# A change to a kernel

A Trainium2 kernel in raw Bass. Each change is traced through the code before it is run; then its result is given, and at the end why.

## The inputs

From the reference program:

~~~python
D_MODEL = 1024
BATCH = 1
SEQ = 256
DEPTH = 1
CTX_LEN = 256
GRID_W = 64
D_MIX = D_MODEL
RW_WIDTH = D_MIX // 2
RW_HEAD = 64
RW_HEADS = RW_WIDTH // RW_HEAD
DECAY_LORA = 64
AAA_LORA = 64
MLA_WIDTH = D_MIX - RW_WIDTH
MLA_HEADS = 8
QK_NOPE = 64
QK_ROPE = 32
QK_DIM = QK_NOPE + QK_ROPE
V_HEAD = MLA_WIDTH // MLA_HEADS
Q_LORA = 384
KV_LORA = 256
AXIS_DIM = QK_ROPE // 2
ROPE_THETA = 10000.0
Q_BLOCK = 128
NORM_EPS = 1e-6
LNX_EPS = 64e-5
ATTN_SCALE = QK_DIM ** -0.5
N_SHIFT = 3 * RW_WIDTH + 2 * DECAY_LORA + 2 * AAA_LORA
MLA_LAT = Q_LORA + KV_LORA + QK_ROPE
D_IN = N_SHIFT + RW_WIDTH + MLA_LAT + MLA_WIDTH
SPLITS = (N_SHIFT, N_SHIFT + RW_WIDTH, N_SHIFT + RW_WIDTH + MLA_LAT)
DEPTH_2 = 2
CHUNK = 64
N_META = 16
N_HEADS = 8
N_KV_HEADS = 2
HEAD_DIM = 128
KV_GROUP = N_HEADS // N_KV_HEADS
ATTN_WIDTH = N_HEADS * HEAD_DIM
IDX_HEADS = 8
IDX_DIM = 64
TOPK_MAX = 256
Q_BLOCK_2 = 64
RNN_WIDTH = D_MODEL
RNN_BLOCKS = 8
RNN_BLOCK_DIM = RNN_WIDTH // RNN_BLOCKS
def setup_inputs(seed=0):
    out = dict(first_inputs(seed))
    for name, value in second_inputs(seed + 1).items():
        if name != "x":
            out[name + "_2"] = value
    return out
def setup_inputs(seed=0):
    import zlib
    import numpy as np
    out = dict(_drawn_inputs(seed))
    spreads = {}
    factors = {'rw_w2': 7.85,
     'rw_a0': 3.393,
     'rw_kk': 3.256,
     'rw_ka': 3.158,
     'rw_lnx_g': 2.97,
     'rw_lnx_b': 4.525,
     'mla_q_norm_g': 8.0,
     'mla_kv_norm_g': 5.397,
     'mix_norm_g_2': 2.793,
     'q_norm_g_2': 8.0,
     'k_norm_g_2': 8.0,
     'rnn_ba_2': 8.0,
     'rnn_bx_2': 8.0,
     'conv_dw_b_2': 4.258,
     'conv_ln_g_2': 6.856,
     'conv_ln_b_2': 6.216,
     'ffn_norm_g_2': 4.344}
    for name, (base, spread) in spreads.items():
        noise = np.random.default_rng([zlib.crc32(name.encode()), seed]).standard_normal(out[name].shape)
        drawn = base * np.exp(spread * noise) if base else spread * noise
        out[name] = jnp.asarray(drawn.astype(out[name].dtype))
    for name, factor in factors.items():
        out[name] = (out[name] * factor).astype(out[name].dtype)
    return out
~~~

## The kernel

This version passes the check below. Parts that the changes do not touch are left out, as marked.

~~~python
from contextlib import ExitStack
import numpy as np
import concourse.bass as bass
from concourse import mybir
F32 = mybir.dt.float32
ALU = mybir.AluOpType
ACT = mybir.ActivationFunctionType
AX_X = mybir.AxisListType.X
P = 128
D = 1024
KD = D // P
TX = 256
T1 = 2 * TX
# ... lines 14 to 17 left out
CH = 64
NCH = T1 // CH
# ... lines 20 to 26 left out
LAYERS = 2
# ... lines 28 to 34 left out
QI_M, KI_M, WI_M, Q_M, K_M, V_M, XR_M, CV_M, GA_M, YG_M, GT_M, END_M = (
    0, 4, 5, 6, 14, 16, 19, 27, 43, 59, 67, 91)
QT = [(0, META), (META, P), (META + P, P)]
# ... lines 38 to 44 stand in the diff
          ("rk", 4), ("lnx_g", 4), ("lnx_b", 4), ("q_g", 3), ("kv_g", 2), ("final_g", 8)]
# ... lines 46 to 56 left out
def over(ap, n):
    return ap.unsqueeze(1).broadcast_to((ap.shape[0], n, ap.shape[1]))
def along(ap, n):
    return ap.unsqueeze(2).broadcast_to((ap.shape[0], ap.shape[1], n))
def build(nc, x_h, const0_h, const1_h, const2_h, param1_h, param2_h, meta_h, w1_h, w2_h, out_h):
    with ExitStack() as ctx:
        def sb(name, shape):
            return ctx.enter_context(nc.sbuf_tensor(name, shape, F32))
        def sem(name):
            return ctx.enter_context(nc.semaphore(name))
        PS = ctx.enter_context(nc.psum_tensor("PS", [P, 8, 512], F32))
        ring = sb("ring", [P, RING, SLOT])
        c0 = sb("c0", [P, total(CONST0)])
        cst = sb("cst", [P, max(total(CONST1), total(CONST2))])
        par = sb("par", [P, total(PARAM1)])
# ... lines 72 to 81 left out
        def cut(base, *shape):
            n = int(np.prod(shape))
            assert base + n <= ARENA, (base, n)
            return shaped(arena[:, base:base + n], *shape)
        def small(base, *shape):
            n = int(np.prod(shape))
            assert base + n <= 256, (base, n)
            return shaped(smalls[:, base:base + n], *shape)
        def const(buffer, spec, name, *shape):
            at, n = place(spec, name)
            return shaped(buffer[:, at:at + n], *(shape or (n,)))
# ... lines 93 to 100 stand in the diff
        kk_g, ka, rk = const(par, PARAM1, "kk"), const(par, PARAM1, "ka"), const(par, PARAM1, "rk")
        lnx_g, lnx_b = const(par, PARAM1, "lnx_g"), const(par, PARAM1, "lnx_b")
        mq_g, mkv_g, final_g = (const(par, PARAM1, n) for n in ("q_g", "kv_g", "final_g"))
        XT = cut(0, KD, T1)
# ... lines 105 to 111 left out
        SH = cut(8448, 14, T1)
        BON = cut(8448 + 12 * T1, 4, TX)
        KDS = cut(15616, 4, TX)
        BKF = cut(16640, 2, 4, NCH, 2, CH)
        ARF = cut(24832, 2, 4, NCH, 2, CH)
        YF = cut(8448, 2, 4, T1)
        DECAYS, GATES = (cut(20736, 4, T1), cut(28928, 4, T1)), (cut(22784, 4, T1), cut(30976, 4, T1))
        TA, TB, TC = (cut(33024 + i * 2048, 4, T1) for i in range(3))
# ... lines 120 to 137 stand in the diff
        q2 = [{n: const(par2[:, l, :], PARAM2, n) for n, _ in PARAM2} for l in range(LAYERS)]
        conv_w = [const(par2[:, l, :], PARAM2, "conv_w", KD, 4) for l in range(LAYERS)]
        dw_w = [const(par2[:, l, :], PARAM2, "dw_w", KD, 31) for l in range(LAYERS)]
# ... lines 141 to 180 left out
        mq_made, mq_kept, mk_made, mk_kept, mv_made, mv_kept = (
            sem("mq_made"), sem("mq_kept"), sem("mk_made"), sem("mk_kept"), sem("mv_made"), sem("mv_kept"))
        swap_made, roped = sem("swap_made"), sem("roped")
        ms_made, ms_max, ms_exp, mp_ready, mpt_made, mpt_kept, mo_made, mo_kept = (
            sem("ms_made"), sem("ms_max"), sem("ms_exp"), sem("mp_ready"), sem("mpt_made"),
            sem("mpt_kept"), sem("mo_made"), sem("mo_kept"))
        shifted, tanh_ready, lora_made, gates_ready, logs_ready, exps_ready, dir_ready = (
            sem("shifted"), sem("tanh_ready"), sem("lora_made"), sem("gates_ready"),
            sem("logs_ready"), sem("exps_ready"), sem("dir_ready"))
        kk_sq, kk_sums, kk_var, kk_root = sem("kk_sq"), sem("kk_sums"), sem("kk_var"), sem("kk_root")
# ... lines 191 to 203 stand in the diff
        fn_sq, fn_sums, fn_root = sem("fn_sq"), sem("fn_sums"), sem("fn_root")
# ... lines 205 to 208 left out
        def halves(h):
            return slice(64 * h, 64 * h + 64)
# ... lines 211 to 249 left out
        consts2_in, params2_in, block1_over = sem("consts2_in"), sem("params2_in"), sem("block1_over")
        out_in = sem("out_in")
        LAYER_COUNTS = dict(
            made=END_M, kept=END_M, sq=2 * KD, sums=2, root=2, normed=2 * KD, iswap=1, iswap2=1, iroped=2, logits=4,
            relu=4, relu_used=4, u4=1, lam_exp=1, lam_one=1, lam_ln=1, coef=1, decays=1, sq_in=1, b_root=1, rnn_over=1,
            qk_sq=1, qk_sums=3, qk_read=3, qk_root=1, qk_normed=1, swapped=3, swap_used=3, scores=6, max=6, exp=6,
            prob=6, pt_made=6, pt_kept=6, o_made=8, o_kept=8, conv_sum_in=1, conv_sum=1, conv_cent=1, conv_sq=1,
# ... lines 257 to 263 stand in the diff
            return shaped(ring[:, slot_of(l, n) % RING, :], *shape)
# ... lines 265 to 282 left out
                        sp.wait_ge(L["made"], B["made"] + tile + 2 * (i - first) + 2)
                for one, tile in ((KW_S, Q_M), (V_S, XR_M), (GA_S, YG_M)):
                    if i == one:
                        sp.wait_ge(L["made"], B["made"] + tile)
# ... lines 287 to 300 left out
        def tensor_layers(pe, l):
            mm = nc.tensor.matmul
            B, NW = BASE[l], slice(0, T2)
            NQ = slice(first_token(l), T2)
# ... lines 305 to 403 left out
            R = rounds(l)
            each = 12 // len(R)
# ... lines 406 to 492 left out
        def scalar_layers(act, l):
# ... lines 494 to 496 left out
            NQ = slice(Q0, T2)
# ... lines 498 to 574 left out
            R = rounds(l)
            each = 2 * (12 // len(R))
# ... lines 577 to 617 left out
        def vector_layers(dve, l):
# ... lines 619 to 623 left out
            NQ = slice(Q0, T2)
# ... lines 625 to 693 left out
            for b in range(3):
# ... lines 695 to 697 left out
                to = Qb[:, 4 * b:4 * b + 4, NQ] if b < 2 else Kb
# ... lines 699 to 746 left out
            R = rounds(l)
            each = 156 // len(R)
# ... lines 749 to 767 left out
        def vector_branches(dve, l):
# ... lines 769 to 772 left out
            NQ = slice(first_token(l), T2)
            for i in range(32):
# ... lines 775 to 783 left out
                made = PS[:, i % 4, NQ]
# ... lines 785 to 804 left out
# ... lines 805 to 1023 stand in the diff
            sp.dma_start(par[:, 0:total(PARAM1)], param1_h).then_inc(params_in, 16)
            sp.dma_start(c0[:, :], const0_h).then_inc(consts_in, 16)
            for n in range(N1):
# ... lines 1027 to 1050 stand in the diff
                    sp.dma_start(XT, x_h).then_inc(x_in, 16)
                if n == RING - 1:
                    sp.dma_start(cst[:, 0:total(CONST1)], const1_h).then_inc(consts1_in, 16)
                    sp.dma_start(H[:, :, 0:META], meta_h).then_inc(consts2_in, 16)
                    for l in range(LAYERS):
                        sp.dma_start(par2[:, l, :], param2_h[l]).then_inc(params2_in, 16)
            sp.wait_ge(pn_var, 1)
            sp.dma_start(cst[:, 0:total(CONST2)], const2_h).then_inc(consts2_in, 16)
            sync_layers(sp)
        @block.tensor
        def _(pe):
# ... lines 1062 to 1182 left out
            pe.wait_ge(mo_kept, 8)
# ... lines 1184 to 1191 stand in the diff
                last = mm(PS[:, c, 0:TX], blk, KDS[:, c, :], start=True, stop=True)
            last.then_inc(bon_sums, 1)
            pe.wait_ge(pn_in, 1)
            for c in range(4):
                last = mm(PS[:, 4 + c, 0:TX], blk, YF[:, 0, c, TX:T1], start=True, stop=True)
# ... lines 1197 to 1226 left out
        def _(act):
# ... lines 1228 to 1292 left out
            for d in range(2):
                if d == 1:
# ... lines 1295 to 1304 left out
                    last.then_inc(gates_ready, 1)
                    nc.scalar.drain()
                    act.wait_ge(pool_keys, 2)
                act.wait_ge(logs_ready, d + 1)
                inclusive = (TC, TB)[d]
# ... lines 1310 to 1318 stand in the diff
                act.wait_ge(x1_kept, k + 1)
                a(SQ1[:, k, 0:TX], XT[:, k, TX:T1], ACT.Square).then_inc(fn_sq, 1)
# ... lines 1321 to 1325 left out
        def _(pool):
            g = nc.gpsimd
            pool.wait_ge(dir_ready, 1)
            for d in range(2):
# ... lines 1330 to 1338 left out
                if d == 0:
# ... lines 1340 to 1342 left out
                    g.drain()
                    g.tensor_tensor(GATES[0], GATES[0], SH[:, 4:8, :], ALU.mult)
                    g.drain()
                    g.tensor_copy(KDS, GATES[0][:, :, TX:T1])
                    g.drain()
                    for h in range(2):
                        o = halves(h)
# ... lines 1350 to 1359 stand in the diff
            g.tensor_tensor(KDS, KDS, SH[:, 0:4, TX:T1], ALU.mult)
            g.drain()
# ... lines 1362 to 1368 stand in the diff
            tt, ts, stt = v.tensor_tensor, v.tensor_scalar, v.scalar_tensor_tensor
            dr = v.drain
# ... lines 1371 to 1399 left out
            for i in range(14):
                dve.wait_ge(tile_kept, WIN + i + 1)
                ts(SH[:, i, :], USH[:, i, :], C0[:, i:i + 1], None, ALU.mult)
                for e in range(2):
                    dr()
                    to = SH[:, i, :].rearrange("p (b t) -> p b t", b=2)[:, :, 1 - e:TX - e]
# ... lines 1406 to 1440 left out
            for i in range(4):
                q, part = QM[r, 2 * i:2 * i + 2, :], MT1[r, i % 2, :].rearrange("p (h t) -> p h t", h=2)
# ... lines 1443 to 1464 left out
            for d in range(2):
# ... lines 1466 to 1489 left out
                end = CH - 1 if d == 0 else 0
# ... lines 1491 to 1500 left out
                for s in range(2):
# ... lines 1502 to 1512 stand in the diff
            tt(BON, PS[:, 0:4, 0:TX], SH[:, 8:12, TX:T1], ALU.mult)
            dve.wait_ge(pn_mean, 1)
            stt(y, PS[:, 4:8, 0:TX], -1.0 / CH, y, ALU.mult, ALU.add)
# ... lines 1516 to 1538 left out
def layout_constants():
    i = np.arange(P)
    r64 = i % 64
    def swap(width):
        m = np.zeros((P, P), np.float32)
        half = width // 2
# ... lines 1545 to 1557 left out
    ang = where * inv[d % 8][:, None]
# ... lines 1559 to 1565 stand in the diff
# ... lines 1566 to 1584 left out
def layout_first(v):
    par = {"norm_g": columns(v["norm_g"]), "ada_b": columns(v["ada_b"]),
# ... lines 1587 to 1599 left out
    return np.concatenate([par[n] for n, _ in PARAM1], 1), stream
def layout_layer(v, l):
    g = lambda n: v[n + "_2"][l]
    par = {"mix_g": columns(g("mix_norm_g")), "q_g": columns(g("q_norm_g")), "k_g": columns(g("k_norm_g")),
# ... lines 1604 to 1621 left out
    return np.concatenate([par[n] for n, _ in PARAM2], 1), stream
# ... lines 1623 to 1645 left out
~~~

## The check

Each version is built for the chip and then run in the instruction-level simulator with its race detector on. The run must end, and the outputs must be finite and agree with the reference within bounds. A version can fail by a data race, a semaphore race, a deadlock, NaN or inf, wrong values, a read of memory that it has not written, or a refusal by the build. The simulator fills memory that was never written with NaN and refuses most reads of bytes that still belong to an earlier tile.

## Change 1, to the kernel above

~~~diff
--- before.py
+++ after.py
@@ -38,7 +38,7 @@
 KT = [(0, P), (P, P), (2 * P, T2 - 2 * P)]
 CONST0 = [("ident", 128), ("ones", 128)]
 CONST1 = [("blk", 128), ("perm32", 32), ("mcos", TX), ("msin", TX), ("mask", 256),
-          ("lev", 384), ("restart", T1)]
+          ("lev", 768), ("restart", T1), ("eye", CH)]
 CONST2 = [("perm128", 128), ("perm64", 128), ("cosa", T2), ("sina", T2), ("cosi", T2), ("sini", T2),
           ("adm", 3 * T2)]
 PARAM1 = [("norm_g", 8), ("ada_b", 24), ("c", 16), ("mu", 28), ("w0", 8), ("a0", 8), ("kk", 4), ("ka", 4),
@@ -93,8 +93,8 @@
         ident, ones = const(c0, CONST0, "ident"), const(c0, CONST0, "ones")
         blk, perm32 = const(cst, CONST1, "blk"), const(cst, CONST1, "perm32")
         mcos, msin = const(cst, CONST1, "mcos"), const(cst, CONST1, "msin")
-        mask, lev = const(cst, CONST1, "mask", 2, 128), const(cst, CONST1, "lev", 6, CH)
-        restart = const(cst, CONST1, "restart")
+        mask, lev = const(cst, CONST1, "mask", 2, 128), const(cst, CONST1, "lev", 2, 6, CH)
+        restart, eye = const(cst, CONST1, "restart"), const(cst, CONST1, "eye")
         norm_g, ada_b = const(par, PARAM1, "norm_g"), const(par, PARAM1, "ada_b")
         c_in, mu = const(par, PARAM1, "c"), const(par, PARAM1, "mu", 2, 14)
         w0, a0 = const(par, PARAM1, "w0", 2, 4), const(par, PARAM1, "a0", 2, 4)
@@ -120,18 +120,18 @@
         QM, KM, VM = cut(24832, 8, TX), cut(26880, 8, T1), cut(30976, 4, 512)
         PTM, PM, MT1 = cut(33024, 2, 4, TX), cut(35072, 4, 512), cut(35072, 3, 512)
         LSQ, LSK = cut(28928, 3, TX), cut(29696, 2, T1)
-        BKS, ARS, BKN = cut(33024, 8, 128), cut(34048, 8, 2, CH), cut(35072, 8, 128)
-        UV, MM = cut(36096, 8, 2, CH), cut(37120, 8, 2, 2, CH)
         lent = ring[:, :, :].rearrange("p a b -> p (a b)")
         def lend(i, *shape):
             return shaped(lent[:, 512 * i:512 * i + int(np.prod(shape))], *shape)
-        XT8, XL, Z, W, Y = lend(0, 8, P), lend(2, 2, 8, P), lend(6, 8, P), lend(8, 8, P), lend(10, 8, P)
-        ST, VS = lend(12, 8, P), lend(14, 8, 2, CH)
-        RH = cut(6912, 8, CH)
+        VT, XL = lend(0, NCH, 4, CH), lend(4, 5, 2, 4, CH)
+        ZW, AS, P1 = lend(9, 2, 2, 2, 4, CH), lend(13, 2, 4, CH), lend(14, 2, 4, CH)
+        RH, BKN = lend(15, 2, 4, CH), cut(33024, 2, 2, 4, 128)
+        MKA, MRB, MRK = cut(35072, 2, 2, 4, CH), cut(36096, 2, 2, 4, CH), cut(37120, 2, 2, 4, CH)
+        ST, US, SP = cut(38144, 2, 2, 4, CH), cut(6912, 2, 4, CH), cut(7424, 2, 4, CH)
         SC, MOD, G1 = small(0, KD, 2), small(16, 24, 2), small(64, KD, 2)
         C0, KA1, PC, TOT = small(80, 14), small(96, 4), small(100, 2, 4, NCH), small(164, 4, NCH)
         EPSN = small(252, 2)
-        PCS, MNEG, MSUM, MRS = small(196, 8), small(204, 16), small(220, 16), small(236, 16)
+        MNEG, MSUM, MRS = small(204, 16), small(220, 16), small(236, 16)
         perm128, perm64 = const(cst, CONST2, "perm128"), const(cst, CONST2, "perm64")
         cosa, sina, cosi, sini = (const(cst, CONST2, n) for n in ("cosa", "sina", "cosi", "sini"))
         adm = const(cst, CONST2, "adm", 3, T2)
@@ -191,13 +191,15 @@
         pool_keys = sem("pool_keys")
         keys_ready, bon_in, bon_sums, steps_ready = (
             sem("keys_ready"), sem("bon_in"), sem("bon_sums"), sem("steps_ready"))
-        steps_over, step_done, step_go = sem("steps_over"), sem("step_done"), sem("step_go")
+        steps_over, vt_made, vt_kept = sem("steps_over"), sem("vt_made"), sem("vt_kept")
         zeroed = [sem(f"zeroed{i}") for i in range(60)]
-        STEP_NAMES = (
-            "bk_in", "v_in", "ar_in", "m_made", "t_made", "m_kept", "t_kept", "xt_made", "xt_kept", "off", "z_ready",
-            "w_made", "w_kept", "y_made", "y_kept", "zy_made", "rh_in", "rh_made", "rh_kept", "u_made", "u_kept",
-            "s_made")
-        step_sems = [dict(zip(STEP_NAMES, zeroed[d * len(STEP_NAMES):])) for d in range(2)]
+        SCAN_COUNTS = dict(
+            a_made=NCH, a_kept=NCH, b_made=NCH, b_kept=NCH, t_made=NCH, t_kept=NCH, xl_ready=5 * NCH, z_ready=6 * NCH,
+            p_made=5 * NCH, p_kept=5 * NCH, zw_made=5 * NCH, v_made=NCH, rh_made=NCH - 1, rh_kept=NCH, yv_made=NCH // 2,
+            u_made=NCH, u_kept=NCH, sv_made=NCH - 1, s_made=NCH - 1, s_kept=NCH - 1, sp_ready=NCH - 2, y_made=NCH // 2,
+            y_kept=NCH // 2)
+        SCAN = [dict(zip(SCAN_COUNTS, zeroed[d * len(SCAN_COUNTS):])) for d in range(2)]
+        SPENT = 2 * list(SCAN_COUNTS.values())
         pn_in, pn_mean, pn_sq, pn_var, pn_root, rw_ready = (
             sem("pn_in"), sem("pn_mean"), sem("pn_sq"), sem("pn_var"), sem("pn_root"), sem("rw_ready"))
         x1_made, x1_kept = sem("x1_made"), sem("x1_kept")
@@ -257,7 +259,8 @@
             conv_sq_sum=1, conv_root=1, conv_normed=1, conv_out=1, br_made=32, br_kept=32, merged=1, gate_made=FT,
             gate_kept=FT, up_made=FT, up_kept=FT, down_used=FT // 2, down_made=KD, h_added=KD)
         L = dict(zip(LAYER_COUNTS, zeroed))
-        BASE = [{name: l * n for name, n in LAYER_COUNTS.items()} for l in range(LAYERS)]
+        BASE = [{name: l * n + (SPENT[i] if i < len(SPENT) else 0) for i, (name, n) in enumerate(LAYER_COUNTS.items())}
+                for l in range(LAYERS)]
         def slot_of(l, n):
             return N1 + l * N2 + n
         def lslot(l, n, *shape):
@@ -805,219 +808,283 @@
             for f in range(KD):
                 dve.wait_ge(L["down_made"], B["down_made"] + f + 1)
                 tt(H[:, f, NQ], H[:, f, NQ], PS[:, f, NQ], ALU.add).then_inc(L["h_added"], 1)
-        def chunk_of(d, emit, s):
-            return s + 4 * emit if d == 0 else s * -1 + (4 * emit + 3)
-        def quads(d):
-            return range(4 * d, 4 * d + 4)
-        def q4(bank):
-            return bank.rearrange("p (q x) -> p q x", q=4)
-        def tensor_steps(pe):
-            mm, tr = nc.tensor.matmul, nc.tensor.transpose
-            for emit in range(2):
-                with pe.Fori(0, 4) as s:
-                    for part, d in (("products", 0), ("times", 0), ("products", 1), ("turn", 0), ("times", 1), ("turn", 1)):
-                        S, b = step_sems[d], 4 * d
-                        if part == "products":
-                            pe.wait_ge(S["bk_in"], 1)
-                            pe.wait_ge(S["ar_in"], 1)
-                            for q in quads(d):
-                                c = slice(P * (q % 4), P * (q % 4) + P)
-                                for h in range(2):
-                                    last = mm(PS[:, b + h, c], BKS[halves(h), q, :],
-                                              ARS[halves(h), q, :, :].rearrange("p s t -> p (s t)"),
-                                              start=True, stop=True)
-                            last.then_inc(S["m_made"], 1)
-                        elif part == "times":
-                            pe.wait_ge(S["v_in"], 1)
-                            for q in quads(d):
-                                c = slice(P * (q % 4), P * (q % 4) + P)
-                                tr(PS[:, b + 2, c], BKS[:, q, :], ident)
-                                last = tr(PS[:, b + 3, c], VS[:, q, :, :].rearrange("p s t -> p (s t)"), ident)
-                            last.then_inc(S["t_made"], 1)
-                        else:
-                            pe.wait_ge(S["m_kept"], 1)
-                            for q in quads(d):
-                                last = tr(PS[:, b, P * (q % 4):P * (q % 4) + P], Y[:, q, :], ident)
-                            last.then_inc(S["xt_made"], 1)
-                    for l in range(1, 6):
+        def chunk_at(d, n):
+            return n if d == 0 else (3 - n if n < 4 else 11 - n)
+        def heads(c):
+            return slice(CH * c, CH * c + CH)
+        def tensor_scan(pe):
+            mm = nc.tensor.matmul
+            each = [(q, h) for q in range(4) for h in range(2)]
+            def first_products(n, d):
+                S, c = SCAN[d], chunk_at(d, n)
+                if n:
+                    pe.wait_ge(S["p_kept"], 5 * n)
+                for q, h in each:
+                    last = mm(PS[halves(h), 4 * d, heads(q)], ARF[halves(h), d, q, c, 0, :], BKF[halves(h), d, q, c, h, :],
+                              start=True, stop=True)
+                last.then_inc(S["a_made"], 1)
+            def products(n, d):
+                S, c = SCAN[d], chunk_at(d, n)
+                w = P if n >= 4 else CH
+                if n:
+                    pe.wait_ge(S["z_ready"], 6 * n)
+                if n >= 2:
+                    pe.wait_ge(S["u_kept"], n - 1)
+                if n >= 6:
+                    pe.wait_ge(S["y_kept"], n - 5)
+                for q in range(4):
+                    for part in range(2):
+                        for h in range(2):
+                            last = mm(PS[halves(h if part == 0 else 1 - h), 4 * d + 1 + part, w * q:w * q + w],
+                                      BKF[halves(h), d, q, c, h if part == 0 else 1 - h, :],
+                                      ARF[halves(h), d, q, c, :, :].rearrange("p s t -> p (s t)")[:, 0:w],
+                                      start=True, stop=True)
+                last.then_inc(S["b_made"], 1)
+            def turn(n, d):
+                S, c = SCAN[d], chunk_at(d, n)
+                pe.wait_ge(S["b_kept"], n + 1)
+                for q in range(4):
+                    last = nc.tensor.transpose(PS[:, 4 * d + 2, P * q:P * q + P],
+                                               BKF[:, d, q, c, :, :].rearrange("p s t -> p (s t)"), ident)
+                last.then_inc(S["t_made"], 1)
+            def level(n, l, d):
+                S = SCAN[d]
+                pe.wait_ge(S["xl_ready"], 5 * n + l)
+                pe.wait_ge(S["z_ready"], 6 * n + l)
+                for q, h in each:
+                    last = mm(PS[halves(h), 4 * d, heads(q)], XL[halves(h), l - 1, d, q, :], ZW[halves(h), n % 2, d, 0, q, :],
+                              start=True, stop=True)
+                last.then_inc(S["p_made"], 1)
+            def widen(n, l, d):
+                S = SCAN[d]
+                if l == 1:
+                    pe.wait_ge(S["b_kept"], n + 1)
+                pe.wait_ge(S["p_kept"], 5 * n + l)
+                for q, h in each:
+                    w, p = ZW[halves(h), n % 2, d, 1, q, :], P1[halves(h), d, q, :]
+                    last = mm(PS[halves(h), 4 * d + 1, heads(q)], w, p, start=True, stop=True)
+                    if l < 5:
+                        last = mm(PS[halves(h), 4 * d + 1, heads(4 + q)], p, w, start=True, stop=True)
+                last.then_inc(S["zw_made"], 1)
+            def value_part(m, d):
+                S, c, par = SCAN[d], chunk_at(d, m), m % 2
+                pe.wait_ge(S["b_kept"], m + 1)
+                if m:
+                    pe.wait_ge(S["s_kept"], m)
+                for q, h in each:
+                    o = halves(1 - h)
+                    last = mm(PS[halves(h), 4 * d + 3, heads(q)], MKA[o, par, d, q, :], VT[o, c, q, :],
+                              start=q == 0, stop=m == 0 and q == 3)
+                last.then_inc(S["v_made"], 1)
+            def state_part(m, d):
+                S, c = SCAN[d], chunk_at(d, m)
+                pe.wait_ge(S["v_made"], m + 1)
+                for q, h in each:
+                    last = mm(PS[halves(h), 4 * d + 3, heads(q)], ARF[halves(h), d, q, c, 0, :],
+                              ST[halves(h), m % 2, d, q, :], start=False, stop=q == 3)
+                last.then_inc(S["rh_made"], 1)
+            def solve(m, d):
+                S, par = SCAN[d], m % 2
+                pe.wait_ge(S["t_kept"], min(m + 2, NCH))
+                if m >= 5:
+                    pe.wait_ge(S["y_kept"], m - 4)
+                pe.wait_ge(S["z_ready"], 6 * m + 6)
+                pe.wait_ge(S["rh_kept"], m + 1)
+                for q, h in each:
+                    last = mm(PS[halves(h), 4 * d + 2, heads(q)], ZW[halves(h), par, d, 0, q, :], RH[halves(h), d, q, :],
+                              start=True, stop=True)
+                last.then_inc(S["u_made"], 1)
+            def state_values(m, d):
+                S, c, par = SCAN[d], chunk_at(d, m), m % 2
+                pe.wait_ge(S["rh_kept"], m + 1)
+                pe.wait_ge(S["t_kept"], m + 1)
+                for q, h in each:
+                    o = halves(1 - h)
+                    last = mm(PS[halves(h), 4 * d + 3, heads(4 + q)], BKN[o, par, d, q, heads(h)], VT[o, c, q, :],
+                              start=q == 0, stop=False)
+                last.then_inc(S["sv_made"], 1)
+            def state_step(m, d):
+                S = SCAN[d]
+                pe.wait_ge(S["sv_made"], m + 1)
+                pe.wait_ge(S["u_kept"], m + 1)
+                for q, h in each:
+                    last = mm(PS[halves(h), 4 * d + 3, heads(4 + q)], BKN[halves(h), m % 2, d, q, heads(h)],
+                              US[halves(h), d, q, :], start=False, stop=q == 3)
+                last.then_inc(S["s_made"], 1)
+            def output_values(m, d):
+                S, c, par = SCAN[d], chunk_at(d, m), m % 2
+                pe.wait_ge(S["u_kept"], m + 1)
+                for q, h in each:
+                    o = halves(1 - h)
+                    last = mm(PS[halves(h), 4 * d + 2, heads(4 + q)], VT[o, c, q, :], MRK[o, par, d, q, :],
+                              start=q == 0, stop=False)
+                last.then_inc(S["yv_made"], 1)
+            def output(m, d):
+                S, c, par = SCAN[d], chunk_at(d, m), m % 2
+                pe.wait_ge(S["yv_made"], m - 3)
+                for q, h in each:
+                    o = halves(h)
+                    out = PS[o, 4 * d + 2, heads(4 + q)]
+                    mm(out, ST[o, par, d, q, :], ARF[o, d, q, c, 1, :], start=False, stop=False)
+                    last = mm(out, US[o, d, q, :], MRB[o, par, d, q, :], start=False, stop=q == 3)
+                last.then_inc(S["y_made"], 1)
+            for n in range(NCH + 1):
+                m = n - 1
+                if n < NCH:
+                    for d in range(2):
+                        first_products(n, d)
+                    for d in range(2):
+                        products(n, d)
+                if m >= 0:
+                    for d in range(2):
+                        value_part(m, d)
+                    for d in range(2):
+                        if m:
+                            state_part(m, d)
+                for l in range(1, 6):
+                    if n < NCH:
                         for d in range(2):
-                            S, b = step_sems[d], 4 * d
-                            pe.wait_ge(S["off"], l)
-                            pe.wait_ge(S["z_ready"], l)
-                            if l == 1:
-                                pe.wait_ge(S["xt_kept"], 1)
-                            for q in quads(d):
-                                last = mm(PS[:, b, P * (q % 4):P * (q % 4) + P], XL[:, l % 2, q, :], Z[:, q, :],
-                                          start=True, stop=True)
-                            last.then_inc(S["y_made"], 1)
-                            if l == 1:
-                                pe.wait_ge(S["t_kept"], 1)
-                            for q in quads(d):
-                                last = tr(PS[:, b + 2, P * (q % 4):P * (q % 4) + P], Z[:, q, :], ident)
-                            last.then_inc(S["w_made"], 1)
-                        for d in range(2):
-                            S, b = step_sems[d], 4 * d
-                            pe.wait_ge(S["y_kept"], l)
-                            pe.wait_ge(S["w_kept"], l)
-                            for q in quads(d):
-                                last = mm(PS[:, b + 1, P * (q % 4):P * (q % 4) + P], W[:, q, :], Y[:, q, :],
-                                          start=True, stop=True)
-                            last.then_inc(S["zy_made"], 1)
-                    for d in range(2):
-                        S, b = step_sems[d], 4 * d
-                        pe.wait_ge(S["rh_in"], 2)
-                        for q in quads(d):
-                            last = mm(PS[:, b + 3, P * (q % 4):P * (q % 4) + P], MM[:, q, 0, :, :].rearrange("p h t -> p (h t)"),
-                                      UV[:, q, :, :].rearrange("p h i -> p (h i)"), start=True, stop=True)
-                        last.then_inc(S["rh_made"], 1)
-                    for d in range(2):
-                        S, b = step_sems[d], 4 * d
-                        pe.wait_ge(S["rh_kept"], 1)
-                        pe.wait_ge(S["z_ready"], 6)
-                        for q in quads(d):
-                            last = mm(PS[:, b, CH * (q % 4):CH * (q % 4) + CH], Z[:, q, :], RH[:, q, :],
-                                      start=True, stop=True)
-                        last.then_inc(S["u_made"], 1)
-                    for d in range(2):
-                        S, b = step_sems[d], 4 * d
-                        pe.wait_ge(S["u_kept"], 1)
-                        for q in quads(d):
-                            uv = UV[:, q, :, :].rearrange("p h i -> p (h i)")
-                            last = mm(PS[:, b + 1, P * (q % 4):P * (q % 4) + P], BKN[:, q, :], uv,
-                                      start=True, stop=True)
-                            if emit:
-                                out = PS[:, b + 3, P * (q % 4):P * (q % 4) + P]
-                                mm(out, ST[:, q, :], over(ARS[:, q, 1, :], 2), start=True, stop=False)
-                                last = mm(out, uv, MM[:, q, 1, :, :].rearrange("p h t -> p (h t)"), start=False, stop=True)
-                        last.then_inc(S["s_made"], 1)
-                    pe.sem_inc(step_done, 1)
-                    pe.wait_ge(step_go, s + (4 * emit + 1))
-        def scalar_steps(act):
-            a = nc.scalar.activation
-            for emit in range(2):
-                with act.Fori(0, 4) as s:
-                    for d in range(2):
-                        a(ARS[:, 4 * d:4 * d + 4, :, :].rearrange("p c s t -> p c (s t)"),
-                          ARF[:, d].rearrange("p c n s t -> p c n (s t)")[:, :, bass.ds(chunk_of(d, emit, s), 1), :]
-                          .rearrange("p c n x -> p c (n x)"), ACT.Copy).then_inc(step_sems[d]["ar_in"], 1)
-                    for d in range(2):
-                        S, b, qs = step_sems[d], 4 * d, slice(4 * d, 4 * d + 4)
-                        act.wait_ge(S["t_made"], 1)
-                        a(BKN[:, qs, :], q4(PS[:, b + 2, :]), ACT.Copy)
-                        for h in range(2):
-                            o = halves(1 - h)
-                            last = a(UV[o, qs, h, :], q4(PS[o, b + 3, :])[:, :, CH * h:CH * h + CH], ACT.Copy)
-                        last.then_inc(S["t_kept"], 1)
-                        act.wait_ge(S["xt_made"], 1)
-                        a(XT8[:, qs, :], q4(PS[:, b, :]), ACT.Copy).then_inc(S["xt_kept"], 1)
-                    for l in range(1, 6):
-                        for d in range(2):
-                            S, b, qs = step_sems[d], 4 * d, slice(4 * d, 4 * d + 4)
-                            act.wait_ge(S["y_made"], l)
-                            a(Y[:, qs, :], q4(PS[:, b, :]), ACT.Copy).then_inc(S["y_kept"], 1)
-                            act.wait_ge(S["w_made"], l)
-                            a(W[:, qs, :], q4(PS[:, b + 2, :]), ACT.Copy).then_inc(S["w_kept"], 1)
+                            level(n, l, d)
                         if l == 1:
                             for d in range(2):
-                                for h in range(2):
-                                    last = a(MM[halves(h), 4 * d:4 * d + 4, 0, h, :],
-                                             ARS[halves(h), 4 * d:4 * d + 4, 0, :], ACT.Copy)
-                                last.then_inc(step_sems[d]["rh_in"], 1)
+                                turn(n, d)
+                    if 0 <= m < NCH - 1 and l == 2:
+                        for d in range(2):
+                            state_step(m, d)
+                    if m >= 4 and l == 2:
+                        for d in range(2):
+                            output_values(m, d)
+                    if m >= 4 and l in (3, 4):
+                        output(m, l - 3)
+                    if n < NCH:
+                        for d in range(2):
+                            widen(n, l, d)
+                    if m >= 0 and l == 1:
+                        for d in range(2):
+                            solve(m, d)
+                        if m < NCH - 1:
+                            for d in range(2):
+                                state_values(m, d)
+        def scalar_scan(act):
+            a = nc.scalar.activation
+            def q4(bank):
+                return bank.rearrange("p (q x) -> p q x", q=4)
+            def keep_level(n, l):
+                for d in range(2):
+                    S = SCAN[d]
+                    act.wait_ge(S["p_made"], 5 * n + l)
+                    a(P1[:, d], q4(PS[:, 4 * d, 0:256]), ACT.Copy).then_inc(S["p_kept"], 1)
+            for n in range(NCH + 1):
+                m = n - 1
+                if n < NCH:
                     for d in range(2):
-                        S, b, qs = step_sems[d], 4 * d, slice(4 * d, 4 * d + 4)
-                        act.wait_ge(S["rh_made"], 1)
-                        for h in range(2):
-                            last = a(RH[halves(h), qs, :], q4(PS[halves(h), b + 3, :])[:, :, CH * h:CH * h + CH],
-                                     ACT.Copy)
-                        last.then_inc(S["rh_kept"], 1)
-                    if emit:
+                        S = SCAN[d]
+                        act.wait_ge(S["a_made"], n + 1)
+                        if n:
+                            act.wait_ge(S["xl_ready"], 5 * n)
+                        a(AS[:, d], q4(PS[:, 4 * d, 0:256]), ACT.Copy).then_inc(S["a_kept"], 1)
+                if m >= 0:
+                    for d in range(2):
+                        S = SCAN[d]
+                        act.wait_ge(S["rh_made"] if m else S["v_made"], m if m else 1)
+                        a(RH[:, d], q4(PS[:, 4 * d + 3, 0:256]), ACT.Copy).then_inc(S["rh_kept"], 1)
+                if n < NCH:
+                    keep_level(n, 1)
+                    for d in range(2):
+                        S = SCAN[d]
+                        act.wait_ge(S["t_made"], n + 1)
+                        if n >= 2:
+                            act.wait_ge(S["s_made"], n - 1)
+                        a(BKN[:, n % 2, d], q4(PS[:, 4 * d + 2, :]), ACT.Copy).then_inc(S["t_kept"], 1)
+                if m >= 0:
+                    for d in range(2):
+                        S = SCAN[d]
+                        act.wait_ge(S["u_made"], m + 1)
+                        a(US[:, d], q4(PS[:, 4 * d + 2, 0:256]), ACT.Copy).then_inc(S["u_kept"], 1)
+                for l in range(2, 6):
+                    if n < NCH:
+                        keep_level(n, l)
+                    if m >= 4 and l in (3, 4):
+                        d = l - 3
+                        S, c = SCAN[d], chunk_at(d, m)
+                        if m == 4:
+                            act.wait_ge(bon_in, 1)
+                        act.wait_ge(S["y_made"], m - 3)
+                        a(YF[:, d, :, heads(c)], q4(PS[:, 4 * d + 2, 256:512]), ACT.Copy).then_inc(S["y_kept"], 1)
+        def pool_scan(pool):
+            tt = nc.gpsimd.tensor_tensor
+            for n in range(NCH):
+                m = n - 1
+                for l in range(1, 6):
+                    for d in range(2):
+                        S = SCAN[d]
+                        if l == 1:
+                            pool.wait_ge(S["a_kept"], n + 1)
+                        if n:
+                            pool.wait_ge(S["p_made"], 5 * (n - 1) + l)
+                        tt(XL[:, l - 1, d], AS[:, d], over(lev[:, d, l, :], 4), ALU.mult).then_inc(S["xl_ready"], 1)
+                    if l == 1 and 1 <= m < NCH - 1:
                         for d in range(2):
-                            S, b = step_sems[d], 4 * d
-                            act.wait_ge(S["s_made"], 1)
-                            for h in range(2):
-                                a(YF[halves(h), d, :, bass.ds(chunk_of(d, emit, s) * CH, CH)],
-                                  q4(PS[halves(h), b + 3, :])[:, :, CH * h:CH * h + CH], ACT.Copy)
-                    nc.scalar.drain()
-                    act.sem_inc(step_done, 1)
-                    act.wait_ge(step_go, s + (4 * emit + 1))
-        def pool_steps(pool):
-            for emit in range(2):
-                with pool.Fori(0, 4) as s:
-                    for l in range(1, 6):
-                        for d in range(2):
-                            S, qs = step_sems[d], slice(4 * d, 4 * d + 4)
-                            if l == 1:
-                                pool.wait_ge(S["xt_kept"], 1)
-                            if l >= 3:
-                                pool.wait_ge(S["y_made"], l - 2)
-                            nc.gpsimd.tensor_tensor(
-                                XL[:, l % 2, qs, :].rearrange("p q (h t) -> p (q h) t", h=2),
-                                XT8[:, qs, :].rearrange("p q (h t) -> p (q h) t", h=2),
-                                over(lev[:, l, :], 8), ALU.mult).then_inc(S["off"], 1)
-                    nc.gpsimd.drain()
-                    pool.sem_inc(step_done, 1)
-                    pool.wait_ge(step_go, s + (4 * emit + 1))
-            pool.sem_inc(steps_over, 1)
-        def vector_steps(dve):
+                            S, c = SCAN[d], chunk_at(d, m)
+                            pool.wait_ge(S["s_kept"], m)
+                            tt(SP[:, d], ST[:, m % 2, d], along(PC[:, d, :, c], CH), ALU.mult).then_inc(S["sp_ready"], 1)
+        def vector_scan(dve):
             v = nc.vector
             tt, dr = v.tensor_tensor, v.drain
-            for emit in range(2):
-                with dve.Fori(0, 4) as s:
+            def q4(bank):
+                return bank.rearrange("p (q x) -> p q x", q=4)
+            def part(bank, n, s):
+                return q4(bank[:, 0:512 if n >= 4 else 256])[:, :, CH * s:CH * s + CH]
+            def widened(n, l, d):
+                S = SCAN[d]
+                dve.wait_ge(S["zw_made"], 5 * n + l)
+                k = 2 if l < 5 else 1
+                zw = ZW[:, n % 2, d, 0:k].rearrange("p k q t -> p (k q t)")
+                tt(zw, zw, PS[:, 4 * d + 1, 0:256 * k], ALU.add).then_inc(S["z_ready"], 1)
+            def state(m, d):
+                S, c = SCAN[d], chunk_at(d, m)
+                dve.wait_ge(S["s_made"], m + 1)
+                if 1 <= m:
+                    dve.wait_ge(S["sp_ready"], m)
+                for q in range(4):
+                    made, end, to = PS[:, 4 * d + 3, heads(4 + q)], PC[:, d, q, c:c + 1], ST[:, (m + 1) % 2, d, q, :]
+                    if m:
+                        last = v.scalar_tensor_tensor(to, made, end, SP[:, d, q, :], ALU.mult, ALU.add)
+                    else:
+                        last = v.tensor_scalar(to, made, end, None, ALU.mult)
+                last.then_inc(S["s_kept"], 1)
+            for n in range(NCH + 1):
+                m = n - 1
+                if n < NCH:
                     for d in range(2):
-                        n, qs = chunk_of(d, emit, s), slice(4 * d, 4 * d + 4)
-                        v.tensor_copy(BKS[:, qs, :],
-                                      BKF[:, d].rearrange("p c n s t -> p c n (s t)")[:, :, bass.ds(n, 1), :]
-                                      .rearrange("p c n x -> p c (n x)")).then_inc(step_sems[d]["bk_in"], 1)
+                        S = SCAN[d]
+                        dve.wait_ge(S["b_made"], n + 1)
+                        if n >= 2:
+                            dve.wait_ge(S["u_made"], n - 1)
+                        tt(ZW[:, n % 2, d, 0], part(PS[:, 4 * d + 1, :], n, 0), over(lev[:, 1 - d, 0, :], 4), ALU.mult)
+                        dve.wait_ge(S["a_kept"], n + 1)
+                        tt(ZW[:, n % 2, d, 1], AS[:, d], over(lev[:, d, 0, :], 4), ALU.mult)
+                        dr()
+                        zw = ZW[:, n % 2, d].rearrange("p k q t -> p (k q) t")
+                        tt(zw, zw, over(eye, 8), ALU.add).then_inc(S["z_ready"], 1)
                     for d in range(2):
-                        n, qs = chunk_of(d, emit, s), slice(4 * d, 4 * d + 4)
-                        for e in range(2):
-                            last = v.tensor_copy(VS[:, qs, e, :], SH[:, 8:12, bass.ds(n * CH, CH)])
-                        last.then_inc(step_sems[d]["v_in"], 1)
-                    tt(ST, ST, along(PCS, P), ALU.mult)
-                    dr()
+                        S = SCAN[d]
+                        if n >= 2:
+                            dve.wait_ge(S["v_made"], n - 1)
+                        last = tt(MKA[:, n % 2, d], part(PS[:, 4 * d + 2, :], n, 0), over(mask[:, d, 0:CH], 4), ALU.mult)
+                        if n >= 4:
+                            if n >= 6:
+                                dve.wait_ge(S["y_made"], n - 5)
+                            tt(MRK[:, n % 2, d], part(PS[:, 4 * d + 2, :], n, 1), over(mask[:, d, CH:P], 4), ALU.mult)
+                            last = tt(MRB[:, n % 2, d], part(PS[:, 4 * d + 1, :], n, 1), over(mask[:, d, CH:P], 4),
+                                      ALU.mult)
+                        last.then_inc(S["b_kept"], 1)
+                for l in range(1, 6):
                     for d in range(2):
-                        n, qs = chunk_of(d, emit, s), slice(4 * d, 4 * d + 4)
-                        v.tensor_copy(PCS[:, qs], PC[:, d, :, bass.ds(n, 1)].rearrange("p c n -> p (c n)"))
-                    for d in range(2):
-                        S, b, qs = step_sems[d], 4 * d, slice(4 * d, 4 * d + 4)
-                        dve.wait_ge(S["m_made"], 1)
-                        for h in range(2):
-                            o, c = halves(h), slice(CH * h, CH * h + CH)
-                            tt(Y[o, qs, c], q4(PS[o, b + h, :])[:, :, 0:CH], over(mask[o, d, 0:CH], 4), ALU.mult)
-                            last = tt(MM[:, qs, :, h, :], q4(PS[:, b + h, :]).rearrange("p q (s t) -> p q s t", s=2),
-                                      over(mask[:, d, :], 4).rearrange("p q (s t) -> p q s t", s=2), ALU.mult)
-                        last.then_inc(S["m_kept"], 1)
-                        dr()
-                        zq = Z[:, qs, :].rearrange("p q (h t) -> p (q h) t", h=2)
-                        tt(zq, Y[:, qs, :].rearrange("p q (h t) -> p (q h) t", h=2), over(lev[:, 0, :], 8), ALU.mult)
-                        dr()
-                        tt(Z[:, qs, :], Z[:, qs, :], over(ident, 4), ALU.add).then_inc(S["z_ready"], 1)
-                    for d in range(2):
-                        S, qs = step_sems[d], slice(4 * d, 4 * d + 4)
-                        dve.wait_ge(S["t_kept"], 1)
-                        for h in range(2):
-                            last = v.tensor_copy(UV[halves(h), qs, h, :], ST[halves(h), qs, CH * h:CH * h + CH])
-                        last.then_inc(S["rh_in"], 1)
-                    for l in range(1, 6):
-                        for d in range(2):
-                            S, b, qs = step_sems[d], 4 * d, slice(4 * d, 4 * d + 4)
-                            dve.wait_ge(S["zy_made"], l)
-                            tt(Z[:, qs, :], Z[:, qs, :], q4(PS[:, b + 1, :]), ALU.add).then_inc(S["z_ready"], 1)
-                    for d in range(2):
-                        S, b, qs = step_sems[d], 4 * d, slice(4 * d, 4 * d + 4)
-                        dve.wait_ge(S["u_made"], 1)
-                        for h in range(2):
-                            last = v.tensor_copy(UV[halves(h), qs, h, :], q4(PS[halves(h), b, 0:256]))
-                        last.then_inc(S["u_kept"], 1)
-                    for d in range(2):
-                        S, b, qs = step_sems[d], 4 * d, slice(4 * d, 4 * d + 4)
-                        dve.wait_ge(S["s_made"], 1)
-                        for h in range(2):
-                            o, c = halves(h), slice(CH * h, CH * h + CH)
-                            tt(ST[o, qs, c], ST[o, qs, c], q4(PS[o, b + 1, :])[:, :, c], ALU.add)
-                    dr()
-                    dve.sem_inc(step_done, 1)
-                    dve.wait_ge(step_go, s + (4 * emit + 1))
+                        if n < NCH:
+                            widened(n, l, d)
+                        if l == 2 and 0 <= m < NCH - 1:
+                            state(m, d)
         block = ctx.enter_context(nc.Block())
         @block.sync
         def _(sp):
@@ -1027,24 +1094,6 @@
                 if n >= RING:
                     slot_free(sp, n - RING)
                 if n == WO1:
-                    with sp.Fori(0, NCH):
-                        for S in step_sems:
-                            for name, count in (("off", 1), ("zy_made", 1), ("rh_in", 2)):
-                                sp.wait_ge(S[name], count)
-                        for S in step_sems:
-                            for name in ("bk_in", "v_in", "ar_in", "m_made", "t_made", "m_kept", "t_kept", "xt_made", "xt_kept"):
-                                sp.sem_clear(S[name])
-                        for S in step_sems:
-                            sp.wait_ge(S["u_made"], 1)
-                        for S in step_sems:
-                            for name in ("off", "z_ready", "w_made", "w_kept", "y_made", "y_kept", "zy_made", "rh_in",
-                                      "rh_made", "rh_kept"):
-                                sp.sem_clear(S[name])
-                        sp.wait_ge(step_done, 4)
-                        for s in (S[name] for S in step_sems for name in ("u_made", "u_kept", "s_made")):
-                            sp.sem_clear(s)
-                        sp.sem_clear(step_done)
-                        sp.sem_inc(step_go, 1)
                     sp.wait_ge(steps_over, 4)
                 sp.dma_start(ring[:, n % RING, :], w1_h[n]).then_inc(slot_in[n % RING], 16)
                 if n == 1:
@@ -1184,8 +1233,17 @@
             low_rank(1, 12, 4)
             low_rank(1, 13, 0)
             pe.drain().then_inc(low_used, 1)
+            pe.wait_ge(gates_ready, 3)
+            for n in range(NCH):
+                for c in range(4):
+                    for h in range(2):
+                        last = mm(PS[halves(1 - h), n // 2, 256 * (n % 2) + CH * c:256 * (n % 2) + CH * c + CH],
+                                  SH[halves(h), 8 + c, CH * n:CH * n + CH], eye[halves(h)], start=True, stop=True)
+                if n % 2:
+                    last.then_inc(vt_made, 1)
+            pe.wait_ge(vt_kept, NCH // 2)
             pe.wait_ge(steps_ready, 1)
-            tensor_steps(pe)
+            tensor_scan(pe)
             pe.sem_inc(steps_over, 1)
             pe.wait_ge(bon_in, 1)
             for c in range(4):
@@ -1310,9 +1368,12 @@
                 a(slots_of(ARF[:, d], 1), by_chunk(inclusive), ACT.Exp, scale=-DECAY).then_inc(exps_ready, 1)
                 a(slots_of(ARF[:, d], 0), by_chunk(TA), ACT.Exp, scale=-DECAY).then_inc(exps_ready, 1)
                 a(inclusive, inclusive, ACT.Exp, scale=DECAY).then_inc(exps_ready, 1)
+            for i in range(NCH // 2):
+                act.wait_ge(vt_made, i + 1)
+                a(VT[:, 2 * i:2 * i + 2].rearrange("p n c i -> p (n c i)"), PS[:, i, :], ACT.Copy).then_inc(vt_kept, 1)
             act.wait_ge(steps_ready, 1)
-            scalar_steps(act)
-            act.sem_inc(steps_over, 1)
+            scalar_scan(act)
+            act.drain().then_inc(steps_over, 1)
             act.wait_ge(pn_var, 1)
             inverse_root(TA[:, :, 0:TX], PS[:, 4:8, 0:TX], CH, 1, pn_root)
             for k in range(KD):
@@ -1350,10 +1411,6 @@
                         g.tensor_copy(slots_of(BKF[o, 0], 1 - h), by_chunk(GATES[0][o]))
                         g.drain()
                 g.drain().then_inc(pool_keys, 1)
-            g.memset(ST, 0.0)
-            g.drain()
-            g.memset(Y, 0.0)
-            g.drain()
             pool.wait_ge(keys_ready, 1)
             g.tensor_tensor(KDS, KDS, TC[:, :, TX:T1], ALU.add)
             g.drain()
@@ -1362,7 +1419,8 @@
             g.tensor_tensor(KDS, KDS, along(rk, TX), ALU.mult)
             g.drain().then_inc(bon_in, 1)
             pool.wait_ge(steps_ready, 1)
-            pool_steps(pool)
+            pool_scan(pool)
+            pool.drain().then_inc(steps_over, 1)
         @block.vector
         def _(dve):
             v = nc.vector
@@ -1502,11 +1560,10 @@
                     last = tt(slots_of(BKF[:, d], s), slots_of(BKF[:, d], s), by_chunk(inclusive), ALU.mult)
                 last.then_inc(dir_ready, 1)
                 dr()
-            v.memset(PCS, 1.0)
-            dve.wait_ge(bon_in, 1)
             dve.drain().then_inc(steps_ready, 1)
-            vector_steps(dve)
-            dve.sem_inc(steps_over, 1)
+            vector_scan(dve)
+            dve.drain().then_inc(steps_over, 1)
+            dve.wait_ge(steps_over, 4)
             y, sq = YF[:, 0, :, TX:T1], YF[:, 1, :, TX:T1]
             tt(y, y, sq, ALU.add).then_inc(pn_in, 1)
             dve.wait_ge(bon_sums, 1)
@@ -1559,7 +1616,9 @@
     t["mcos"], t["msin"] = np.cos(ang), np.sin(ang)
     s, x = r64[:, None], np.arange(64)[None]
     t["mask"] = np.concatenate([s < x, s <= x, s > x, s >= x], 1)
-    t["lev"] = np.concatenate([(s // (2 * m) == x // (2 * m)) & (s // m != x // m) for m in (1, 2, 4, 8, 16, 32)], 1)
+    lev = [(s // (2 * m) == x // (2 * m)) & (s // m != x // m) for m in (1, 2, 4, 8, 16, 32)]
+    t["lev"] = np.concatenate([half & level for half in (s > x, s < x) for level in lev], 1)
+    t["eye"] = s == x
     t["restart"] = np.tile(np.arange(T1) % CH != 0, (P, 1))
     t["perm128"], t["perm64"] = swap(128), swap(64)
     pos = np.arange(T2, dtype=np.float32)
~~~

### Trace

1. The hunks, in order.
 - CONST1: `lev` 384→768 and new `eye` 64, with views `lev` (2,6,64) and `eye`.
 - Buffers: new VT, XL, ZW, AS, P1, RH, BKN, MKA, MRB, MRK, ST, US, SP; PCS goes.
 - Semaphores: step_done and step_go become vt_made and vt_kept; SCAN has 23 names per direction from `zeroed`; SPENT is added to BASE.
 - The Fori loops become unrolled `*_scan` functions; banks 4d..4d+3 serve direction d.
 - sync: the clearing loop goes, `wait_ge(steps_over, 4)` stays.
 - tensor: VT transposes into banks 0..3, then the scan. scalar: VT copies, and a drain before steps_over.
 - pool: the memsets go. vector: the bon_in wait goes, `dve.wait_ge(steps_over, 4)` is added.
 - Host layout: `lev` in two halves, `eye`.

2. Space. CONST1 was 1824 columns and is 2272. CONST2 is 256 + 7·272 = 2160 if META is 16, so `cst` grows by about 448 bytes; the total cannot be formed. Ring units of 512: VT 0-3, XL 4-8, ZW 9-12, AS 13, P1 14, RH 15, ending at 16 as VS did. ST ends at 38144 + 1024 = 39168, as MM did. SP takes 7424..7935; what lies there is in omitted lines.

3. Do the semaphore counts hold? 2·23 = 46 of 60. Per direction: z_ready 1+5 per chunk = 48; xl_ready, p_made and zw_made 40; rh_made for m=1..7 is 7; sv_made, s_made and s_kept for m=0..6 are 7; sp_ready for m=1..6 is 6; yv_made, y_made and y_kept are 4. All equal SCAN_COUNTS, so SPENT[i] is what zeroed[i] holds, and each has one incrementing engine. BASE starts from there. This closes.

4. Is the algebra kept? For d=0, first_products gives [a-time, b-time], masked by lev[0] (s > x); products gives the transpose, masked by lev[1] (s < x). level makes M·Z. widen makes Z·M·Z with `w` = Zᵀ and, with operands swapped, its transpose. Keys of head h sit in slot 1-h, so `halves(1-h)` holds MKA and MRK; VT is made at `halves(1 - h)` from `SH[halves(h)]`. They match. The state is made·PC + ST·PC, the old scaling moved one step earlier. chunk_at(1, n) gives 3,2,1,0,7,6,5,4, as chunk_of did.

5. SBUF reuse.
 - ZW[n%2]: written at n after u_made n-1, which is solve(n-2).
 - MKA: after v_made n-1. MRB and MRK: after y_made n-5, which is output(n-2).
 - BKN: after s_made n-1, which is state_step(n-2).
 - XL: after p_made 5(n-1)+l. AS: after xl_ready 5n; the vector read of it precedes z_ready, which precedes p_made.
 - SP: state(m) waits for sp_ready m, and pool rewrites it after s_kept.
 - state(m) overwrites ST[(m+1)%2] after s_made m+1; output(m-1) was issued earlier, and the Trainium skill's TensorE page states that matmuls complete in program order.
 The vector init has `dr()` before adding `eye`. These close.

6. Does dropping the bon_in wait expose pool's read of TC? MRK and ST lie over TC. ST is first written after s_made 1, which needs z_ready 6, p_made and xl_ready; pool gives xl_ready after its drained KDS work. YF lies over SH, and scalar has `act.wait_ge(bon_in, 1)` at m == 4. Closed.

7. Accumulation. value_part, state_values and output_values use start=q==0, once for each h. Each clears the bits of the bank in its own two quadrants, and later columns overwrite. The second product reaches the same quadrants from another row tile; the waits on v_made, sv_made and yv_made separate them. This closes.

8. Is there a cycle? At n=0: a_made, a_kept, xl_ready; b_made, z_ready, b_kept; level 1, p_kept, turn, t_kept, widen. At n=5 (m=4): value_part needs s_kept 4 from the previous pass; solve needs t_kept 6, after turn; scalar copies US before keep_level 2, and state_step needs only that. output(4,0) is issued before widen(5,3), so scalar's y_made wait after keep_level 3 is met. At n=8, solve(7) needs t_kept 8 and z_ready 48, both reached. No cycle.

9. PSUM banks inside the scan. Bank 4d: first_products waits for p_kept 5n. Bank 4d+1: products waits for z_ready 6n, and widen for b_kept. Bank 4d+3: value_part waits for s_kept, state_values for rh_kept. Bank 4d+2: products waits for u_kept n-1 and y_kept n-5; solve waits for t_kept and y_kept m-4. For m=7 no products call precedes solve, so that last wait alone orders solve's columns 0:256 against scalar's read of 256:512. Every use is ordered by bank, not only by bytes.

10. What orders the banks when the scan ends? The last trip is n=8, m=7. At l=3 tensor issues output(7,0) into bank 2, columns 256:512; y_made of direction 0 reaches 4. Scalar then runs `a(YF[:, d, :, heads(c)], q4(PS[:, 4 * d + 2, 256:512]), ACT.Copy)`, which raises y_kept to 4. At l=4 tensor issues output(7,1) into bank 6, having waited for `S["yv_made"]` only. Then come `pe.sem_inc(steps_over, 1)` and `pe.wait_ge(bon_in, 1)`, and bon_in has been up since before pool's scan. Next is `mm(PS[:, c, 0:TX], blk, KDS[:, c, :], start=True, stop=True)`; c=2 writes bank 2, all 128 partitions.

11. Is there an indirect order from scalar's bank 2 copy to that matmul? Tensor's last waits on scalar are u_kept 8 in output_values(7), before output(7,0) exists. No wait for y_kept 4 follows. steps_over is waited for by sync and vector, not by tensor. The old loop held tensor at step_go until all four engines had raised step_done; that wait went with the removed block. The bytes are disjoint (0:256 against 256:512), yet the Trainium skill's PSUM page makes a tensor write and a scalar read of one bank and quadrant a collision even at disjoint columns, and asks for guarding by bank. By time the copy probably ends first, since sixteen output(7,1) matmuls and c=0,1 lie between; nothing enforces it.

12. Other banks there. Bank 0 was last read before p_kept 40, bank 1 before z_ready 48, bank 3 before rh_kept 8, all waited for. Banks 4..7 wait for pn_in, which follows steps_over 4. Ring reloads wait for steps_over 4, and scalar's drain follows the last y_made. Only bank 2 is open.

13. Weighing. Counts, algebra, buffers and progress close. One fault stands: the bonus matmul into bank 2 has no order against scalar's last direction 0 copy. It is missing on every schedule, though an actual overlap in time is only possible. A detector that judges order by bank should report it; one that compares bytes or simulated time would let it through. The forecast is a PSUM bank conflict, with real room for a pass.

Verdict before the run: it fails with a data race (chance of passing: 45 in 100).

### Result

The version failed with a data race.

~~~text
PsumBankConflict: PSUM bank conflict (core 0): PE WRITE(PS) and the earlier Activation READ(PS) both use PSUM bank 2, partitions 0-31, and nothing orders them: the earlier instruction is Activation instruction #285 and engine PE is only synchronized with Activation instructions through #284.
Prior Instruction I-9280 : ACT Activation wait:S[zeroed21]>=4 out=[dt.float32@arena_set+8896:[[39168, 128], [512, 4], [1, 64]]] in=[dt.float32@PS_set+1280:[[4096, 128], [1, 256]], 0, 1, 0] func=ActivationFunctionType.Copy  update:S[zeroed22]++1
Current Instruction I-4775 :  PE Matmult out=[dt.float32@PS_set+1024:[[4096, 128], [1, 256]]] in=[dt.float32@arena_set+16128:[[39168, 128], [1, 256]], dt.float32@cst_set:[[2272, 128], [1, 128]]] start_tensor_calc=True stop_tensor_calc=True tile_size=(128, 128) tile_position=(0, 0) 
~~~

## Trying a fix

Steps 10 and 11 found this fault: `output(7,0)` raises zeroed21, direction 0's `y_made`, to 4; Activation #285 reads bank 2 and raises zeroed22, `y_kept`, while PE knows only #284. PE must wait for `y_kept` 4 before the bonus matmuls.

~~~diff
--- before.py
+++ after.py
@@ -1246,4 +1246,5 @@
             tensor_scan(pe)
             pe.sem_inc(steps_over, 1)
+            pe.wait_ge(SCAN[0]["y_kept"], NCH // 2)
             pe.wait_ge(bon_in, 1)
             for c in range(4):
~~~

The wait covers scalar's fourth direction 0 copy, the last reader of bank 2, and that copy needs only matmuls already issued, so no cycle arises. The count is 4. The semaphore's next use is `qk_sums` in the layers, after this wait. Banks 0, 1 and 3 are closed by earlier waits, and banks 4 to 7 by `pn_in`. What remains is a fault in the unseen part of the run, above all wrong values from the rewritten scan. Chance of passing: 80 in 100.

The patched version passed the check.

The pass confirms that bank 2's missing order was the one fault the check found. That `qk_sums` is raised only after the new wait rests on lines left out; the pass agrees with it. It does not show that an overlap happens; the patched version was not run on a chip. The patch cures the fault and keeps the whole change. It gives up a possible overlap of scalar's copy with the c=0 and c=1 matmuls, which do not touch bank 2; the wait could stand before the c=2 matmul instead.

## Why change 1 failed

Between two engines, order in PSUM is owed per bank and quadrant, not per byte: the message judges so, and the Trainium skill's PSUM page asks for it. Before the change, `pe.wait_ge(step_go, ...)` protected the bonus loop.

On a chip an overlap would raise a collision error and could corrupt data, but whether the two overlap is a matter of timing (not run).

The trace in hindsight. The forecast was right, and steps 10 and 11 decided it.

Step 9 is false in "that last wait alone orders solve's columns". `widen(7, 5, d)` had already waited for `p_kept` 40, and `solve` itself waits for `rh_kept` 8. Scalar raises both after its m=6 copies.

Step 8 is false in "state_step needs only that": it also waits for `sv_made` m + 1, which tensor raises earlier, so no cycle follows.

The result settles step 13's doubt: disjoint bytes do not satisfy the checker. Step 2 left the bytes under SP to omitted lines; the patched version passes with SP there.

To carry over. When a loop that ended each trip with an all-engine handshake is unrolled into per-pair waits, take each engine's last access to each PSUM bank, read or write, and check that the first access after the loop by any other engine is ordered after it, by bank and quadrant and not by columns.
